# A change to a kernel

A Trainium2 kernel in raw Bass. Each change is traced through the code before it is run; then its result is given, and at the end why.

## The inputs

From the reference program:

~~~python
D_MODEL = 1024
BATCH = 1
SEQ = 256
DEPTH = 2
N_MIXERS = 2
N_CONV_LAYERS = (DEPTH + 1) // 2
N_SSD_LAYERS = DEPTH // 2
RMS_EPS = 1e-6
FFN_RESIDUAL_WEIGHT = 0.5
D_FF = 2816
SC_WIDTH = 3
SSD_EXPAND = 2
D_INNER = SSD_EXPAND * D_MODEL
SSD_HEAD_DIM = 64
SSD_HEADS = D_INNER // SSD_HEAD_DIM
SSD_GROUPS = 8
SSD_HPG = SSD_HEADS // SSD_GROUPS
D_STATE = 128
SSD_CONV_WIDTH = 4
SSD_CONV_DIM = D_INNER + 2 * SSD_GROUPS * D_STATE
SSD_IN_DIM = D_INNER + SSD_CONV_DIM + SSD_HEADS
SSD_CHUNK = 128
N_MEM = 256
XA_HEADS = 4
XA_HEAD_DIM = D_MODEL // XA_HEADS
kernel_name = "hybrid_shortconv_ssd_macaron_memxattn"
~~~

The reference program's inputs, by name, type and shape:

~~~text
x: float32 [1, 256, 1024]
mem: float32 [1, 256, 1024]
ffn_norm: float32 [2, 2, 1024]
ffn_w_gate_up: float32 [2, 2, 1024, 5632]
ffn_w_down: float32 [2, 2, 2816, 1024]
mix_norm: float32 [2, 1024]
conv_w_in: float32 [1, 1024, 3072]
conv_kernel: float32 [1, 3, 1024]
conv_w_out: float32 [1, 1024, 1024]
ssd_w_in: float32 [1, 1024, 6176]
ssd_conv_kernel: float32 [1, 4, 4096]
ssd_conv_bias: float32 [1, 4096]
ssd_dt_bias: float32 [1, 32]
ssd_a_log: float32 [1, 32]
ssd_d_skip: float32 [1, 32]
ssd_gate_norm: float32 [1, 2048]
ssd_w_out: float32 [1, 2048, 1024]
xa_norm: float32 [2, 1024]
xa_mem_norm: float32 [2, 1024]
xa_w_q: float32 [2, 1024, 1024]
xa_w_kv: float32 [2, 1024, 2048]
xa_w_o: float32 [2, 1024, 1024]
final_norm: float32 [1024]
~~~

## The kernel

This version passes the check below. Parts that the changes do not touch are left out, as marked.

~~~python
from contextlib import ExitStack
import numpy as np
import concourse.bass as bass
from concourse import mybir
F32 = mybir.dt.float32
F32R = mybir.dt.float32r
ALU = mybir.AluOpType
ACT = mybir.ActivationFunctionType
AX = mybir.AxisListType
P = 128
SEQ = 256
D_MODEL = 1024
KT = D_MODEL // P
D_FF = 2816
FT = D_FF // P
# ... lines 16 to 18 left out
GROUPS = 8
# ... lines 20 to 23 left out
D_INNER = SSD_HEADS * HD
IT = D_INNER // P
GW = D_INNER // GROUPS
EPS = 1e-6
# ... lines 28 to 30 left out
AHEAD = 3
HALF_W = UNIT_W // 2
X_CHUNKS = [(0, 1), (1, 2), (2, 4), (4, 6), (6, 8)]
N_NORMS = 11
C_GAIN = 0
C_EYE = C_GAIN + N_NORMS * KT
C_CONVK = C_EYE + P
C_SSDK = C_CONVK + KT * 3
# ... lines 39 to 45 left out
C_ALL = C_PICK + SSD_HEADS
# ... lines 47 to 66 left out
def trunk(nc, x_t, mem_t, small, w_gu, w_down, w_conv_in, w_conv_out, w_z, w_xbc, w_dt, w_ssd_out,
# ... lines 68 to 72 left out
    with ExitStack() as ctx:
        def sb(name, shape, dt=F32):
            return ctx.enter_context(nc.sbuf_tensor(name, shape, dt))
# ... lines 76 to 86 left out
        a_hi, a_lo, a_lo_at = a[:, 0], a[:, 1], a_hi_at + 4 * FT * SEQ
# ... lines 88 to 112 left out
        cst = sb("cst", [P, C_ALL])
        ones = sb("ones", [P, P])
# ... lines 115 to 120 left out
        acc = [sb(f"acc{i}", [P, SEQ]) for i in range(2)]
# ... lines 122 to 128 left out
        b_nat = [f32_at(f"b_nat{i}", P, at_ + 4 * UNIT_W) for i, at_ in enumerate((w_hi_at[0], w_lo_at[0]))]
        state = f32_at("state", GW, w_hi_at[2] + 4 * UNIT_W)
        xn = sb("xn", [P, 2, GW])
        xd = sb("xd", [P, 2, GW])
        normed = [t[:, i] for t in (t1_all, t2_all, gate_all, xd) for i in range(2)]
        y_off, xs = t1
# ... lines 135 to 143 stand in the diff
            c0 = UNIT_W + SEQ + i % 2 * 2 * H
            d[n] = raw[:, i // 2, c0:c0 + 2 * H].rearrange("p (c h) -> p c h", c=2)
        a_exp, e_acum, dsd, rest = (sb(n, [P, H]) for n in ("a_exp", "e_acum", "dsd", "rest"))
        da = corr[1][:, :].rearrange("p (c h) -> p c h", c=2)
        tri = cst[:, C_TRI:C_TRI + P]
        bank = [ctx.enter_context(nc.psum_tensor(f"bank{i}", [P, 512], F32)) for i in range(8)]
        mem_in, gain_in, cst_in = sem("mem_in"), sem("gain_in"), sem("cst_in")
        x_in = {k0: sem(f"x_in{k0}") for k0, _ in X_CHUNKS}
# ... lines 152 to 155 left out
        unit_done = sem("unit_done")
        evac = [sem(f"evac{b}") for b in range(4)]
# ... lines 158 to 160 left out
        x_ready = sem("x_ready")
        hhi_ready, h_ready = sem("hhi_ready"), sem("h_ready")
        sq_ready, ssq_step, mem_step = sem("sq_ready"), sem("ssq_step"), sem("mem_step")
# ... lines 164 to 182 left out
        yoff_ready, ysum_ready, rmsy_ready = sem("yoff_ready"), sem("ysum_ready"), sem("rmsy_ready")
        y_done, yo_done, zs_ready, y_ready, ysq_ready, yn_ready = (
            sem(n) for n in ("y_done", "yo_done", "zs_ready", "y_ready", "ysq_ready", "yn_ready"))
# ... lines 186 to 188 left out
        def at_least(eng, s, value):
            if isinstance(value, int) and value <= 0:
                return
            eng.wait_ge(s, value)
# ... lines 193 to 196 left out
        def bank_use(phase, t, banks=4):
# ... lines 198 to 205 left out
                pair_count += KT if name in X_COUNT else units
            if name == "down2":
                pair_first["dt"] = pair_count
                pair_count += 1
# ... lines 210 to 215 stand in the diff
            b, use = bank_use(phase, k)
            return evac[b], use + 1
        FINAL_BANKS = ((2, 3), (5, 6))
        H_FIRST = [KT * b for b in range(LAST_NORM)]
        H_NORMED = 8
        PAIRS = GROUPS * HPG // 2
        DECAY_BANKS = (5, 6, 4, 7)
        def decays_by(s):
# ... lines 224 to 230 stand in the diff
                  "yoff": 12, "square": 13, "root": 14, "yn": 15, "yt": 16, "a_rest": 17}
        due = {}
        for stage, after in STEADY.items():
            for g in range(GROUPS):
                due[stage, TAIL.get(stage, {}).get(g, 4 * g + after)] = g
        block = ctx.enter_context(nc.Block())
        @block.sync
        def _(sp):
            def load(n, src, i=0):
                at_least(sp, lo_ready, n - SLOTS + 1 + SLOTS * i)
                sp.dma_start(raw[:, n % SLOTS, 0:width[n]], src).then_inc(landed[n % SLOTS], 16)
            def load_x(k0, k1):
# ... lines 243 to 255 stand in the diff
                for n in range(SLOTS, 3 * SLOTS):
                    load(n, w[n])
                    if n >= 2 * SLOTS:
                        k0 = 2 * (n - 2 * SLOTS)
                        sp.dma_start(mem[:, k0:k0 + 2, :], mem_t[:, k0:k0 + 2, :]).then_inc(mem_in, 16)
                sp.dma_start(cst[:, C_CONVK:C_ALL], small[:, C_CONVK:C_ALL]).then_inc(cst_in, 16)
# ... lines 262 to 277 left out
            for name, units, _ in PHASES:
# ... lines 279 to 284 left out
                if name == "ssd_out":
                    sp.dma_start(mem[:, :, :], mem_t).then_inc(mem_in, 16)
            for c in range(2):
                cols = slice(c * 512, c * 512 + 512)
                sp.wait_ge(out_ready, c + 1)
                sp.dma_start(out_t[:, 0, cols], final[:, 0, cols]).then_inc(out_landed, 16)
                if c == 0:
                    sp.wait_ge(out_ready_act, 1)
                    sp.dma_start(out_t[:, 1, cols], final[:, 1, cols]).then_inc(out_landed, 16)
            sp.wait_ge(out_landed, 16 * 4)
        @block.scalar
        def _(act):
            def copy(out, in_, scale=1.0):
                return nc.scalar.activation(out, in_, ACT.Copy, scale=scale)
            def split(n, i=0):
                if n >= n_units:
                    return
                s = n % SLOTS
                act.wait_ge(landed[s], 16 * (n // SLOTS + 1) + 16 * i)
                at_least(act, unit_done, n - SLOTS + 1 + SLOTS * i)
                copy(w_hi[s][:, 0:width[n]], raw[:, s, 0:width[n]]).then_inc(hi_ready, 1)
            def norm(b):
                act.wait_ge(spread_done, SS_INDEX[b] + 1)
                spread = bank[4][:, 0:SEQ]
                if b == "mem":
                    copy(rms_mem[:, :], spread).then_inc(rms_ready, 1)
                elif b in (2, 6):
                    copy(rms_k[:, :], spread, HEAD_W ** -0.5).then_inc(rms_ready, 1)
                elif b == NORM_MIX0:
                    nc.scalar.activation(rms_k[:, :], spread, ACT.Square)
                    copy(rms[:, :], spread).then_inc(rms_ready, 1)
                elif b == NORM_MIX1:
                    copy(rms[:, :], spread).then_inc(rms_ready, 1)
                else:
                    copy(rms_k[:, :], spread, 0.5)
                    copy(rms[:, :], spread).then_inc(rms_ready, 1)
            def square(b, k):
                at_least(act, ssq_step, ADDS * b + (max(k - 3, 1) if k >= 3 else 0))
                if k == 1:
                    at_least(act, ss_done, SS_INDEX[b])
                nc.scalar.activation(sq[k % 3][:, :], x[:, k, :], ACT.Square).then_inc(sq_ready, 1)
            def new_h(b, k):
                copy(h_hi[:, k, :], x[:, k, :], gain(b, k)).then_inc(hhi_ready, 1)
            def a_part(j, count, src, signal, i=None):
                act.wait_ge(*signal)
                copy(a_hi[:, j, :], src).then_inc(ahi_ready, 1)
            def corr_copy(b, k, n, i=0):
                act.wait_ge(unit_done, n + 1 + 4 * i)
                copy(corr[k % 2][:, :], bank[b][:, SEQ:]).then_inc(corr_ready, 1)
            def ffn_post(f, u, s, i, out):
                q = s // 2
                act.wait_ge(t_ready, 2 * FT * f + u + 1 + 4 * i)
                if s % 2 == 0:
                    nc.scalar.activation(gate[q][:, :], t1[q][:, :], ACT.Silu).then_inc(silu_ready, 1)
                else:
                    copy(out, t2[q][:, :]).then_inc(ahi_ready, 1)
            def ffn(f):
                n0 = first[f"gu{f}"]
# ... lines 343 to 361 stand in the diff
                    corr_copy(1, 1, n0 + 1)
                    split(n0 + 1 + AHEAD)
                    norm({1: 3, 2: 4, 3: 7}[f])
                    ffn_post(f, 0, 0, 0, None)
                    corr_copy(2, 2, n0 + 2)
                    split(n0 + 2 + AHEAD)
                    ffn_post(f, 1, 1, 0, a_hi[:, 0, :])
# ... lines 369 to 375 stand in the diff
                        ffn_post(f, s - 1, (s - 1) % 4, i, a_hi[:, bass.ds(j, 1), :].rearrange("p a n -> p (a n)"))
                        split(n0 + s + AHEAD, i)
                for s in range(4):
                    u = 4 * (turns - 1) + s
                    corr_copy(s, u, n0 + u)
                    ffn_post(f, u - 1, (s - 1) % 4, 0, a_hi[:, (u - 1) // 2, :])
# ... lines 382 to 384 left out
            def project_out(phase, per_tile):
                n0 = first[phase]
                for k in range(KT):
                    for u in range(per_tile):
                        split(n0 + per_tile * k + u + AHEAD)
# ... lines 390 to 396 stand in the diff
                    act.wait_ge(*x_signal(phase, k))
                    if b <= 7:
                        new_h(b, k)
                    square(b, k)
                    if b == NORM_FINAL:
                        copy(mem[:, k, :], x[:, k, :], gain(b, k)).then_inc(scaled, 1)
            def conv():
                n0 = first["conv_in"]
                for t in range(3 * KT):
# ... lines 406 to 408 left out
                    if t % 3 == 2:
                        b, use = bank_use("conv_in", t)
                        act.wait_ge(evac[b], use + 1)
                        copy(a_hi[:, t // 3, :], t2[t // 3 % 2][:, :]).then_inc(ahi_ready, 1)
                project_out("conv_out", 1)
            def attention(layer):
                n0 = first[f"q{layer}"]
                for s in range(24):
# ... lines 417 to 424 left out
                    for h in range(HEADS):
                        if s == 11 + 2 * h:
                            act.wait_ge(max_ready, HEADS * layer + h + 1)
                            for tt in range(2):
                                nc.scalar.activation(probs[h][:, tt, :], bank[5][:, tt * 256:tt * 256 + 256], ACT.Exp,
                                                     bias=neg_mx[:, tt:tt + 1], accum_out=tot[:, tt:tt + 1]).then_inc(exp_ready, 1)
                        if s == 19 + 2 * h:
                            o_part(layer, h)
                    if s < KT:
                        if s + 2 < KT:
                            new_mem(layer, s + 2)
                        b, use = bank_use(f"q{layer}", s)
                        act.wait_ge(evac[b], use + 1)
                        copy(a_hi[:, KT + s, :], t2[s % 2][:, :]).then_inc(ahi_ready, 1)
                    elif s < 2 * KT:
                        b, use = bank_use(f"k{layer}", s - KT)
                        act.wait_ge(evac[b], use + 1)
                        copy(k_hi[:, s - KT, :], gate[s % 2][:, :]).then_inc(kv_hi, 1)
                    elif s % 2:
                        act.wait_ge(unit_done, n0 + s + 1)
                        c = (s - 2 * KT) // 2
                        for mt in range(2):
                            copy(v_hi[:, mt, c * 256:c * 256 + 256], bank[2 * (c % 2) + mt][:, 0:256],
                                 rms_mem_n[:, mt:mt + 1]).then_inc(kv_hi, 1)
# ... lines 449 to 459 left out
            def o_part(layer, h):
                act.wait_ge(o_done, HEADS * layer + h + 1)
                copy(a_hi[:, 2 * h:2 * h + 2, :], bank[7][:, 0:512].rearrange("p (a n) -> p a n", a=2)).then_inc(ohi_ready, 1)
# ... lines 463 to 467 left out
            def evict_z(c):
                act.wait_ge(unit_done, first["z"] + 4 * c + 4)
                for tt in range(2):
                    b = 2 * (c % 2) + tt
                    copy(z[:, tt, c * 512:c * 512 + 512], bank[b][:, :], rms_n[:, tt:tt + 1]).then_inc(evac[b], 1)
            def normed_hi(k):
                act.wait_ge(normed_ready, k + 1)
                copy(a_hi[:, H_NORMED + k, :], normed[k]).then_inc(nhi_ready, 1)
            def ssd():
# ... lines 477 to 480 left out
                for s in range(16):
                    split(nz + s + AHEAD)
                    if s == 2:
                        norm(NORM_MIX1)
                        act.wait_ge(dt_x, 1)
                        nc.scalar.activation(d["e"][:, :, :], d["abs"][:, :, :], ACT.Exp, scale=-1.0).then_inc(dt_e, 1)
                        nc.scalar.activation(a_exp[:, :], cst[:, C_ALOG:C_ALOG + H], ACT.Exp).then_inc(dt_e, 1)
# ... lines 488 to 491 left out
                    if s == 4:
# ... lines 493 to 495 left out
                        copy(rows[0:2 * H, :], acc[0][0:2 * H, :]).then_inc(row_lo, 1)
                        nc.scalar.activation(e_acum[:, :], d["nacum"][:, 1, :], ACT.Exp, scale=-1.0).then_inc(acum_exp, 1)
# ... lines 498 to 507 left out
                for t in range(SSD_STEPS):
# ... lines 509 to 511 left out
                    if ("a_rest", t) in due:
                        g = due["a_rest", t]
                        act.wait_ge(yt_done, g + 1)
                        for u in range(2):
                            j = 2 * g + u
                            copy(a_hi[:, j, :], bank[5][:, u * SEQ:u * SEQ + SEQ], col(C_GATE, j)).then_inc(yhi_ready, 1)
                    if G < GROUPS:
                        act.wait_ge(unit_done, nx + t + 1)
                        at_least(act, xbc_ready, t - 1)
                        nc.scalar.activation(acc[t % 2][:, :], bank[q][:, 0:SEQ], ACT.Identity, bias=col(C_SSDB, t),
                                             scale=col(C_SSDK, 4 * t + 3)).then_inc(conv_begun, 1)
                    if 0 < t <= 4 * GROUPS:
                        silu_xbc(*divmod(t - 1, 4))
                    if ("state", t) in due:
# ... lines 526 to 528 left out
                        copy(state, bank[4][:, 0:GW]).then_inc(st_ready, 1)
# ... lines 530 to 550 left out
                    if ("zs", t) in due:
                        g = due["zs", t]
                        at_least(act, y_ready, g)
                        nc.scalar.activation(zs[:, :, :], z[:, :, g * GW:g * GW + GW], ACT.Silu).then_inc(zs_ready, 1)
# ... lines 555 to 566 stand in the diff
                    new_h(OUT_NORM["ssd_out"], k)
                    square(OUT_NORM["ssd_out"], k)
            def silu_xbc(G, q):
                b, use = bank_use("xbc", q)
                act.wait_ge(evac[b], use + G + 1)
                if q == 0:
                    at_least(act, cb_done, 2 * G)
                elif q == 1:
                    at_least(act, yo_done, G - 2)
                else:
# ... lines 577 to 582 stand in the diff
            nc.scalar.dma_start(raw[:, 0, HALF_W:UNIT_W], w_gu[0][0][:, HALF_W:UNIT_W]).then_inc(landed[0], 16)
            def half_split(n, part):
                if part == 0:
                    act.wait_ge(half_in[n], 16)
# ... lines 587 to 590 left out
            act.wait_ge(gain_in, 16)
            for k in range(KT):
                if k in x_in:
                    act.wait_ge(x_in[k], 16)
                new_h(0, k)
                if k in (0, 1):
                    half_split(0, k)
                if k in (3, 5):
                    half_split(1, (k - 3) // 2)
            split(2)
# ... lines 601 to 608 stand in the diff
            copy(pick[:, :], cst[:, C_PICK:C_PICK + SSD_HEADS]).then_inc(consts, 1)
            attention(0)
            ffn(1)
            ffn(2)
# ... lines 613 to 617 left out
            for c in range(2):
                cols = slice(c * 512, c * 512 + 512)
                copy(final[:, 1, cols], bank[FINAL_BANKS[1][c]][:, :], rms_n[:, 1:2]).then_inc(out_ready_act, 1)
# ... lines 621 to 623 left out
        def _(dve):
            chain = [0]
            def step(ins):
                chain[0] += 1
                ins.then_inc(dve_step, 1)
                dve.wait_ge(dve_step, chain[0])
            def tt(out, a, b, op=ALU.mult):
                return nc.vector.tensor_tensor(out, a, b, op)
# ... lines 632 to 635 left out
            def split(n, i=0):
                if n >= n_units:
                    return
                s = n % SLOTS
                dve.wait_ge(hi_ready, n + 1 + SLOTS * i)
                rest_of(w_lo[s][:, 0:width[n]], raw[:, s, 0:width[n]], w_hi[s][:, 0:width[n]]).then_inc(lo_ready, 1)
# ... lines 642 to 644 left out
            def inverse_root(r, v, sums, w, share):
                i32 = mybir.dt.int32
                step(nc.vector.tensor_scalar(v, sums, share, EPS, ALU.mult, ALU.add))
                step(nc.vector.tensor_scalar(r.bitcast(i32), v.bitcast(i32), -0.5, float(0x5f3759df), ALU.mult, ALU.add))
                for i in range(3):
                    step(stt(w, r, -0.5, v))
                    step(tt(w, w, r))
                    ins = stt(r, w, 1.5, r, op0=ALU.add)
                    if i < 2:
                        step(ins)
                return ins
            def norm(b, out=None):
                dve.wait_ge(ss_done, SS_INDEX[b] + 1)
                inverse_root((rms_n if out is None else out)[:, :], var_n[:, :], bank[4][:, 256:260].rearrange("p (a b) -> p a b", a=2)[:, :, 0],
                             root_n[:, :], 1.0 / D_MODEL).then_inc(rms_n_ready, 1)
            def ffn_sum(f, u, s, i, j):
                q = s // 2
                b, use = bank_use(f"gu{f}", u)
                dve.wait_ge(corr_ready, pair_first[f"gu{f}"] + u + 1 + 4 * i)
                if s % 2 == 0:
                    at_least(dve, silu_ready, FT * f + j - 1)
                else:
                    at_least(dve, a_ready, FFN_A[f] + j - 1)
                out = t1[q] if s % 2 == 0 else t2[q]
                tt(out[:, :], bank[b][:, 0:SEQ], corr[s % 2][:, :], ALU.add).then_inc(evac[b], 1)
            def ffn_mult(f, u, s, i, j):
                q = s // 2
                b, use = bank_use(f"gu{f}", u)
                dve.wait_ge(evac[b], use + 1 + i)
                if s % 2 == 0:
                    tt(t1[q][:, :], t1[q][:, :], rms[:, :]).then_inc(t_ready, 1)
                else:
                    dve.wait_ge(silu_ready, FT * f + j + 1)
                    tt(t2[q][:, :], t2[q][:, :], gate[q][:, :]).then_inc(t_ready, 1)
            def ffn_unit(f, u, s, i, j):
                ffn_sum(f, u, s, i, j)
                ffn_mult(f, u, s, i, j)
                split(first[f"gu{f}"] + u + AHEAD, i)
            def ffn(f):
                n0 = first[f"gu{f}"]
# ... lines 685 to 704 stand in the diff
                    ffn_mult(f, 0, 0, 0, 0)
                    ffn_sum(f, 2, 2, 0, 1)
                    ffn_mult(f, 1, 1, 0, 0)
# ... lines 708 to 714 stand in the diff
                    ffn_unit(f, 4 * (turns - 1) + s, s, 0, 2 * (turns - 1) + s // 2)
                if f == 0:
                    norm("mem", rms_mem_n)
                project_out(f"down{f}", 2, 2, rms_k)
            def project_out(phase, per_tile, banks, scale):
                n0 = first[phase]
                for k in range(KT):
# ... lines 722 to 728 stand in the diff
                        step(tt(acc[k % 2][:, :], acc[k % 2][:, :], scale[:, :]))
                        tt(x[:, k, :], x[:, k, :], acc[k % 2][:, :], ALU.add).then_inc(x_ready, 1)
                    elif scale is not None:
                        dve.wait_ge(unit_done, n0 + k + 1)
                        tt(acc[k % 2][:, :], bank[b][:, 0:SEQ], scale[:, :]).then_inc(evac[b], 1)
                        dve.wait_ge(evac[b], use + 1)
                        tt(x[:, k, :], x[:, k, :], acc[k % 2][:, :], ALU.add).then_inc(x_ready, 1)
                    else:
                        dve.wait_ge(unit_done, n0 + k + 1)
                        tt(x[:, k, :], bank[b][:, 0:SEQ], x[:, k, :], ALU.add).then_inc(evac[b], 1)
# ... lines 739 to 744 left out
            def conv():
                n0 = first["conv_in"]
                for t in range(3 * KT):
# ... lines 748 to 753 left out
                    b, use = bank_use("conv_in", t)
                    dve.wait_ge(unit_done, n0 + t + 1)
                    if q == 0:
                        tt(t1[0][:, :], bank[b][:, 0:SEQ], rms_k[:, :]).then_inc(evac[b], 1)
                        if t:
                            split(n0 + t + AHEAD)
                        dve.wait_ge(evac[b], use + 1)
                    elif q == 1:
                        tt(padded[:, 2:2 + SEQ], bank[b][:, 0:SEQ], t1[0][:, :]).then_inc(evac[b], 1)
                        if t > 1:
                            split(n0 + t + AHEAD)
                        dve.wait_ge(evac[b], use + 1)
# ... lines 766 to 768 left out
                    else:
                        at_least(dve, a_ready, CONV_A + j - 1)
                        tt(t2[j % 2][:, :], bank[b][:, 0:SEQ], acc[0][:, :]).then_inc(evac[b], 1)
                        split(n0 + t + AHEAD)
                project_out("conv_out", 1, 4, rms)
            def softmax_max(layer, h):
# ... lines 775 to 778 left out
                nc.vector.tensor_scalar(neg_mx[:, :], mx[:, :], -1.0, None, ALU.mult).then_inc(max_ready, 1)
            def softmax_norm(layer, h):
                dve.wait_ge(exp_ready, 2 * (HEADS * layer + h) + 2)
                step(nc.vector.reciprocal(inv_tot[:, :], tot[:, :]))
                for t in range(2):
                    nc.vector.tensor_scalar(probs[h][:, t, :], probs[h][:, t, :], inv_tot[:, t:t + 1], None,
                                            ALU.mult).then_inc(probs_ready, 1)
# ... lines 786 to 788 left out
            def o_part(layer, h):
                dve.wait_ge(ohi_ready, HEADS * layer + h + 1)
                rest_of(a_lo[:, 2 * h:2 * h + 2, :], bank[7][:, :].rearrange("p (a n) -> p a n", a=2),
                        a_hi[:, 2 * h:2 * h + 2, :]).then_inc(o_ready, 1)
            def attention(layer):
                n0 = first[f"q{layer}"]
                for s in range(24):
# ... lines 796 to 807 left out
                    if s < KT:
                        dve.wait_ge(unit_done, n0 + s + 1)
                        b, use = bank_use(f"q{layer}", s)
                        at_least(dve, a_ready, Q_A[layer] + s - 1)
                        tt(t2[s % 2][:, :], bank[b][:, 0:SEQ], rms_k[:, :]).then_inc(evac[b], 1)
# ... lines 813 to 855 left out
            def dt_chain():
                dve.wait_ge(dt_e, 2)
                nc.vector.tensor_scalar(d["u"][:, :, :], d["e"][:, :, :], 1.0, None, ALU.add).then_inc(dt_u, 1)
# ... lines 859 to 869 left out
            def acum_chain():
                dve.wait_ge(acum_done, 1)
                nc.vector.tensor_scalar(d["nacum"][:, :, :], bank[7][:, 256:256 + 2 * H].rearrange("p (c h) -> p c h", c=2),
                                        -1.0, None, ALU.mult).then_inc(acum_ready, 1)
                dve.wait_ge(acum_ready, 1)
                tt(rest[:, :], bank[7][:, 256 + 2 * H:256 + 3 * H], d["nacum"][:, 0, :], ALU.add).then_inc(acum_ready, 1)
                dve.wait_ge(row_hi, 1)
                rest_of(acc[0][:, :], bank[7][:, 0:SEQ], rows[:, :]).then_inc(row_rest, 1)
                dve.wait_ge(row_lo, 1)
                rest_of(rows[H:2 * H, :], acc[0][H:2 * H, :], rows[H:2 * H, :]).then_inc(rows_ready, 1)
# ... lines 880 to 889 left out
            def ssd():
# ... lines 891 to 893 left out
                tt(acc[1][:, :], bank[7][:, 0:SEQ], corr[0][:, :], ALU.add).then_inc(dt_sum, 1)
# ... lines 895 to 918 left out
                for t in range(SSD_STEPS):
                    G, q = divmod(t, 4)
                    if ("a_rest", t) in due:
                        g = due["a_rest", t]
                        dve.wait_ge(yhi_ready, 2 * g + 2)
                        for u in range(2):
                            j = 2 * g + u
                            stt(a_lo[:, j, :], bank[5][:, u * SEQ:u * SEQ + SEQ], col(C_GATE, j),
                                a_hi[:, j, :].bitcast(F32), op1=ALU.subtract).then_inc(yt_ready, 1)
                    if ("yoff", t) in due:
# ... lines 929 to 933 left out
                        if g >= LATE:
                            dve.wait_ge(yoff_ready, g + 1)
                            dve.wait_ge(y_added, g + 1)
                            tt(y[g % 2][:, 1, :], y[g % 2][:, 1, :], y_off, ALU.add).then_inc(ysum_ready, 1)
                            dve.wait_ge(ysum_ready, g + 1)
                            dve.wait_ge(zs_ready, g + 1)
# ... lines 940 to 954 stand in the diff
                        o = acc[t % 2]
                        for w in range(3):
                            late = 3 - w
                            ins = stt(o[:, late:SEQ], bank[q][:, 0:SEQ - late], col(C_SSDK, 4 * t + w), o[:, late:SEQ], op1=ALU.add)
                            if w < 2:
                                step(ins)
                            else:
                                ins.then_inc(evac[q], 1)
                    if t < SSD_UNITS and q == 3:
                        split(nx + t + AHEAD)
                    if ("y_add", t) in due:
# ... lines 966 to 969 left out
                        tt(y[g % 2][:, :, :], bank[7][:, :].rearrange("p (a n) -> p a n", a=2), xd[:, :, :], ALU.add).then_inc(y_added, 1)
# ... lines 971 to 990 left out
                for k in range(KT):
                    dve.wait_ge(unit_done, nx + SSD_UNITS + k + 1)
                    b, use = bank_use("ssd_out", k)
                    tt(x[:, k, :], bank[b][:, k // 4 * SEQ:k // 4 * SEQ + SEQ], x[:, k, :], ALU.add).then_inc(evac[b], 1)
                    split(nx + SSD_UNITS + k + AHEAD)
                    new_h(OUT_NORM["ssd_out"], k)
            nc.vector.memset(ones[:, :], 1.0).then_inc(ones_set, 1)
# ... lines 998 to 1005 left out
            dve.wait_ge(gain_in, 16)
            for k in range(KT):
                if k in x_in:
                    dve.wait_ge(x_in[k], 16)
# ... lines 1010 to 1027 left out
            for c in range(2):
                cols = slice(c * 512, c * 512 + 512)
                nc.vector.tensor_scalar(final[:, 0, cols], bank[FINAL_BANKS[0][c]][:, :], rms_n[:, 0:1], None, ALU.mult).then_inc(out_ready, 1)
        @block.gpsimd
        def _(pool):
            steps = [0]
            chain = [0]
            def add_squares(b):
                for k in range(1, KT - 1):
                    pool.wait_ge(sq_ready, KT * b + k + 1)
# ... lines 1038 to 1040 left out
                    nc.gpsimd.tensor_tensor(ssq[:, :], first_term[:, :], sq[k % 3][:, :], ALU.add).then_inc(ssq_step, 1)
            def mem_square(i):
                pool.wait_ge(mem_step, 2 * i)
                src = mem[:, bass.ds(i - 1, 1), :].rearrange("p a n -> p (a n)")
                nc.gpsimd.tensor_tensor(mem_sq[:, :], src, src, ALU.mult).then_inc(mem_step, 1)
                pool.wait_ge(mem_step, 2 * i + 1)
                nc.gpsimd.tensor_tensor(mem_ssq[:, :], mem_ssq[:, :], mem_sq[:, :], ALU.add).then_inc(mem_step, 1)
            def a_part(j, count, src):
                pool.wait_ge(ahi_ready, count + 1)
                nc.gpsimd.tensor_tensor(j(a_lo), src, j(a_hi).bitcast(F32), ALU.subtract).then_inc(a_ready, 1)
# ... lines 1051 to 1064 left out
                project_out(f"down{f}")
            def project_out(phase):
                add_squares(OUT_NORM[phase])
            def attention(layer):
# ... lines 1069 to 1082 stand in the diff
                    step(nc.gpsimd.tensor_tensor(w, w, r, ALU.mult))
                    step(nc.gpsimd.tensor_scalar(w, w, -0.5, 1.5, ALU.mult, ALU.add))
                    step(nc.gpsimd.tensor_tensor(r, w, r, ALU.mult), rmsy_ready if i == 2 else pool_step)
            def ssd():
                for k in range(KT):
# ... lines 1088 to 1108 stand in the diff
            for k in range(KT):
                a_part(lambda t, k=k: t[:, k, :], CONV_A + k, t2[k % 2][:, :])
            project_out("conv_out")
            attention(0)
# ... lines 1113 to 1118 left out
        def _(pe):
            def mm(out, lhs, rhs, start, stop, check=False):
                return nc.tensor.matmul(out, lhs, rhs, start=start, stop=stop, skip_group_check=check)
# ... lines 1122 to 1133 left out
            def half(out, k):
                return out[:, k // 4 * SEQ:k // 4 * SEQ + SEQ]
            def unit(n, out, blocks, k0, r, start, stop, i=0, ready=None, check=False, part=None):
# ... lines 1137 to 1144 left out
                if k == blocks - 1:
                    ins.then_inc(unit_done, 1)
            def pair_unit(n, out, blocks, k0, r, start, stop, i=0, ready=None, part=None):
# ... lines 1148 to 1151 left out
                if ks[-1] == blocks - 1:
                    ins.then_inc(unit_done, 1)
            def half_units():
                for t, part in ((0, range(4)), (1, range(4)), (0, range(4, 6)), (1, range(4, 6)), (0, range(6, KT)), (1, range(6, KT))):
# ... lines 1156 to 1160 left out
                    if part[-1] == KT - 1:
                        ins.then_inc(unit_done, 1)
            def opening(one_unit, name, b):
# ... lines 1164 to 1181 left out
                one_unit(first[name] + 3, free(name, 3), KT, 0, h, True, True)
            def norm_sums(b):
                at_least(pe, rms_ready, SS_INDEX[b])
                if b == "mem":
                    pe.wait_ge(mem_step, 2 * KT + 2)
# ... lines 1187 to 1197 stand in the diff
                source = rms_mem_n if b == "mem" else rms_n
                for t in range(2):
                    ins = nc.tensor.transpose(bank[4][:, t * P:t * P + P], source[:, t:t + 1].broadcast_to((P, P)), cst[:, C_EYE:C_EYE + P])
                ins.then_inc(spread_done, 1)
            def free(phase, t, banks=4, i=0):
                b, use = bank_use(phase, t, banks)
                at_least(pe, evac[b], use + i)
                return bank[b]
            def ffn(f):
# ... lines 1207 to 1214 left out
                half = FT // 2
                def pair(i, ready):
                    for t in range(2):
                        out = free(name, t, 2, i)
                        for u in range(2):
                            pair_unit(n0 + 2 * t + u, out, half, u * half, a, u == 0, u == 1, i, ready if t == 0 else None)
                if f == 0:
                    norm_sums("mem")
# ... lines 1223 to 1230 stand in the diff
                    unit(first[name] + t, free(name, t), KT, 0, h, True, True)
            def scores(h):
                for t in range(2):
                    for k in range(2):
                        lq = slice(t * P, t * P + P)
# ... lines 1236 to 1255 left out
            def natural_unit(n, outs, k0, l_hi, l_lo, start, stop, ready=None):
# ... lines 1257 to 1266 left out
                ins.then_inc(unit_done, 1)
# ... lines 1268 to 1300 left out
            def output_tile(layer, t, k0, k1):
# ... lines 1302 to 1311 left out
                if k1 == KT:
                    ins.then_inc(unit_done, 1)
            def wait_v(layer, h):
                for mt in range(2):
                    vb, use = bank_use(f"v{layer}", 2 * h + mt)
# ... lines 1317 to 1347 left out
            def ssd():
# ... lines 1349 to 1352 left out
                for s in range(16):
# ... lines 1354 to 1369 left out
                    if s == 3:
# ... lines 1371 to 1374 left out
                        mm(bank[7][:, 256 + 2 * H:256 + 3 * H], ones[:, :], da[:, 0, 0:H], True, True).then_inc(acum_done, 1)
# ... lines 1376 to 1379 left out
                for t in range(SSD_STEPS):
# ... lines 1381 to 1393 left out
                    if 0 <= g < GROUPS and q == 0:
# ... lines 1395 to 1403 left out
                        nc.tensor.transpose(bank[6][:, 256:384], act_xbc[0][:, 0:P], cst[:, C_EYE:C_EYE + P]).then_inc(cb_done, 1)
                    if t == SSD_UNITS:
                        second_halves(range(1), range(KT - 2))
                    if ("yt", t) in due:
                        g = due["yt", t]
                        pe.wait_ge(yn_ready, 2 * g + 2)
# ... lines 1410 to 1417 left out
                    if ("y", t) in due:
# ... lines 1419 to 1423 left out
                        mm(bank[4][:, 0:GW], b_nat[g % 2], xs, True, True).then_inc(state_done, 1)
# ... lines 1425 to 1432 left out
                    if ("yo", t) in due:
                        g = due["yo", t]
                        pe.wait_ge(st_ready, g + 1)
                        mm(bank[4][:, 256:512], c_t[g % 3][:, P:2 * P], state, True, True).then_inc(yo_done, 1)
                    g = G - 1
                    if 0 <= g < GROUPS and q == 1:
                        pe.wait_ge(xbc_ready, 4 * g + 4)
                        at_least(pe, yt_ready, 2 * (g - 2))
                        for c in range(2):
                            for u in range(2):
                                ins = nc.tensor.transpose(bank[5][:, c * 256 + u * P:c * 256 + u * P + P],
                                                          act_xbc[2 + u][:, c * P:c * P + P], cst[:, C_EYE:C_EYE + P])
                        ins.then_inc(xt_done, 1)
                second_halves(range(1, 3), range(KT - 2))
# ... lines 1447 to 1453 stand in the diff
            project("conv_in", NORM_MIX0, 3 * KT)
            for t in range(KT):
                unit(first["conv_out"] + t, free("conv_out", t), KT, 0, a, True, True,
                     ready=(a_ready, CONV_A) if t == 0 else None)
# ... lines 1458 to 1469 left out
            for b in FINAL_BANKS[0]:
                pe.wait_ge(evac[b], uses["down3"][b])
# ... lines 1472 to 1492 left out
def kernel(**inputs):
# ... lines 1494 to 1501 left out
    ones = np.ones((P, P), np.float32)
# ... lines 1503 to 1505 left out
    small = np.concatenate([
# ... lines 1507 to 1538 left out
~~~

## The check

Each version is built for the chip and then run in the instruction-level simulator with its race detector on. The run must end, and the outputs must be finite and agree with the reference within bounds. A version can fail by a data race, a semaphore race, a deadlock, NaN or inf, wrong values, a read of memory that it has not written, or a refusal by the build. The simulator fills memory that was never written with NaN and refuses most reads of bytes that still belong to an earlier tile. The race detector takes semaphore waits and drains, with what follows from them, as order. Queue order serves between TensorE's matmuls and transposes, except in the row-tile case below; on another engine it does not order a compute instruction's write after an earlier compute instruction's read, whatever the distance. It also counts as data races, when nothing orders them, two engines on one PSUM bank and 32-partition quadrant, reads included; two matmuls from different row tiles of one tiling mode into one bank and quadrant; and two Pool instructions in which different Q7 cores both read or both write the same 16 partitions, the cores being counted from each operand's start partition. A wait on an engine's compute instruction covers its earlier compute instructions. Most reads of SBUF or PSUM bytes last written under another tensor's name are refused, padding included.

## Change 1, to the kernel above

~~~diff
--- before.py
+++ after.py
@@ -135,9 +135,9 @@
         y = [t2_all, sb("y1", [P, 2, GW])]
         sq_y, zs = sq[2], gate_all
         mem_sq, mem_ssq = acc
-        var_y, rms_y = sb("var_y", [P, 2]), sb("rms_y", [P, 2])
-        rms_n, rms_mem_n, var_n, root_n, sum_y, root_y = (
-            sb(n, [P, 2]) for n in ("rms_n", "rms_mem_n", "var_n", "root_n", "sum_y", "root_y"))
+        var_y, rms_y, sum_y = (sb(n, [P, 2, 2]) for n in ("var_y", "rms_y", "sum_y"))
+        rms_n, rms_mem_n, var_n, root_n = (sb(n, [P, 2]) for n in ("rms_n", "rms_mem_n", "var_n", "root_n"))
+        root_y = sb("root_y", [P, 2, 2])
         H = SSD_HEADS
         d = {n: sb("dt_" + n, [P, 2, H]) for n in ("sp", "nacum")}
         for i, n in enumerate(("x", "abs", "e", "u", "ln", "c", "inv")):
@@ -210,6 +210,7 @@
         OUT_NORM = {"down0": 1, "conv_out": 2, "o0": 3, "down1": 4, "down2": 5, "ssd_out": 6, "o1": 7, "down3": 8}
         SS_INDEX = {0: 0, "mem": 1, 1: 2, 2: 3, 3: 4, 4: 5, 5: 6, 6: 7, 7: 8, 8: 9}
         ADDS = KT - 2
+        LAST_TILE = ("down3", KT - 1)
         def x_signal(phase, k):
             if phase in X_COUNT:
                 return x_ready, X_COUNT[phase] + k + 1
@@ -224,7 +225,7 @@
             return 0 if s < 5 else min(PAIRS, s - 4 if s < 12 else 2 * s - 15)
         SSD_UNITS = 4 * GROUPS + KT
         SSD_STEPS = SSD_UNITS + 2
-        LATE = 5
+        LATE, LAST_ROOT = 5, 7
         TAIL = {"y": {7: 35}, "zs": {7: 36}, "state": {7: 36}, "y_add": {7: 36}, "yo": {6: 34, 7: 36}, "yoff": {6: 35, 7: 37},
                 "square": {6: 36, 7: 38}, "root": {6: 37, 7: 38}, "yn": {5: 34, 6: 37, 7: 38}, "yt": {5: 35, 6: 38, 7: 39}, "a_rest": {5: 36, 6: 39, 7: 40}}
         STEADY = {"cb": 4, "xt": 5, "b_nat": 5, "m0": 5, "m1": 6, "xn": 6, "y": 9, "zs": 9, "state": 10, "y_add": 10, "yo": 11,
@@ -243,13 +244,13 @@
                 sp.dma_start(x[:, k0:k1, :], x_t[:, k0:k1, :]).then_inc(x_in[k0], 16)
             def load_start(w):
                 load_x(0, 1)
-                sp.dma_start(cst[:, 0:C_EYE], small[:, 0:C_EYE]).then_inc(gain_in, 16)
                 load_x(1, 2)
                 load_x(2, 4)
                 sp.dma_start(raw[:, 1, 0:HALF_W], w[1][:, 0:HALF_W]).then_inc(half_in[1], 16)
                 load_x(4, 6)
                 load_x(6, 8)
                 sp.dma_start(raw[:, 1, HALF_W:UNIT_W], w[1][:, HALF_W:UNIT_W]).then_inc(landed[1], 16)
+                sp.wait_ge(x_in[2], 16)
                 for n in range(2, SLOTS):
                     load(n, w[n])
                 sp.dma_start(cst[:, C_EYE:C_CONVK], small[:, C_EYE:C_CONVK]).then_inc(eye_in, 16)
@@ -343,19 +344,29 @@
                 turns = FT // 2
                 if f == 0:
                     corr_copy(0, 0, n0)
+                    square(0, 4)
+                    split(4)
+                    square(0, 5)
                     corr_copy(1, 1, n0 + 1)
-                    split(n0 + 1 + AHEAD)
+                    square(0, 6)
+                    split(5)
+                    square(0, 7)
                     act.wait_ge(evac[0], 1)
                     corr_copy(2, 2, n0 + 2)
-                    split(n0 + 2 + AHEAD)
+                    split(6)
                     act.wait_ge(evac[1], 1)
                     corr_copy(3, 3, n0 + 3)
                     nc.scalar.activation(tot[:, 0:1], ones[:, 0:1], ACT.Silu)
-                    split(n0 + 3 + AHEAD)
                     norm(0)
+                    split(7)
                     ffn_post(f, 0, 0, 0, None)
                     ffn_post(f, 1, 1, 0, a_hi[:, 0, :])
                     ffn_post(f, 2, 2, 0, None)
+                    for u in range(4, 8):
+                        corr_copy(u % 4, u, n0 + u)
+                        ffn_post(f, u - 1, (u - 1) % 4, 0, a_hi[:, (u - 1) // 2, :])
+                        if u > 4:
+                            split(u + AHEAD)
                 else:
                     split(n0 + AHEAD)
                     corr_copy(0, 0, n0)
@@ -369,7 +380,7 @@
                     corr_copy(3, 3, n0 + 3)
                     ffn_post(f, 2, 2, 0, None)
                     split(n0 + 3 + AHEAD)
-                with act.Fori(1, turns - 1) as i:
+                with act.Fori(1 if f else 2, turns - 1) as i:
                     for s in range(4):
                         corr_copy(s, s, n0 + s, i)
                         j = 2 * i + (s - 1) // 2
@@ -390,7 +401,7 @@
                     if phase == "down0" and k == 1:
                         norm("mem")
                     b = OUT_NORM[phase]
-                    if per_tile == 2:
+                    if per_tile == 2 and (phase, k) != LAST_TILE:
                         corr_copy(k % 2, k, n0 + 2 * k + 1)
                     if phase[0] == "o" and k == 0:
                         nc.scalar.activation(tot[:, 0:1], ones[:, 0:1], ACT.Silu)
@@ -555,12 +566,12 @@
                     if ("square", t) in due:
                         g = due["square", t]
                         act.wait_ge(y_ready, g + 1)
-                        at_least(act, rmsy_ready, g)
+                        at_least(act, rmsy_ready, g - 1)
                         for c in range(2):
                             if g or c:
                                 act.wait_ge(ysq_ready, 2 * g + c)
                             nc.scalar.activation(sq_y[:, :], y[g % 2][:, c, :], ACT.Square,
-                                                 accum_out=sum_y[:, c:c + 1]).then_inc(ysq_ready, 1)
+                                                 accum_out=sum_y[:, g % 2, c:c + 1]).then_inc(ysq_ready, 1)
                 for k in range(KT):
                     split(nx + SSD_UNITS + k + AHEAD)
                     act.wait_ge(*x_signal("ssd_out", k))
@@ -577,6 +588,7 @@
                     at_least(act, xt_done, G)
                 out = c_t[G % 3] if q == 1 else act_xbc[q]
                 nc.scalar.activation(out, acc[q % 2][:, :], ACT.Silu).then_inc(xbc_ready, 1)
+            nc.scalar.dma_start(cst[:, 0:C_EYE], small[:, 0:C_EYE]).then_inc(gain_in, 16)
             nc.scalar.dma_start(raw[:, 0, 0:HALF_W], w_gu[0][0][:, 0:HALF_W]).then_inc(half_in[0], 16)
             act.wait_ge(ones_set, 1)
             copy(corr[0][:, 0:P], ones[:, :])
@@ -601,8 +613,7 @@
             for k in range(3):
                 square(0, k)
             split(3)
-            for k in range(3, KT):
-                square(0, k)
+            square(0, 3)
             ffn(0)
             conv()
             act.wait_ge(cst_in, 16)
@@ -685,20 +696,25 @@
                 turns = FT // 2
                 split(n0 + AHEAD)
                 ffn_sum(f, 0, 0, 0, 0)
-                ffn_sum(f, 1, 1, 0, 0)
                 if f == 0:
-                    split(n0 + 1 + AHEAD)
+                    split(4)
+                    ffn_sum(f, 1, 1, 0, 0)
+                    split(5)
                     ffn_sum(f, 2, 2, 0, 1)
-                    split(n0 + 2 + AHEAD)
+                    norm(0)
+                    split(6)
                     ffn_sum(f, 3, 3, 0, 1)
-                    norm(0)
-                    split(n0 + 3 + AHEAD)
+                    split(7)
                     dve.wait_ge(rms_ready, SS_INDEX[0] + 1)
-                    ffn_mult(f, 0, 0, 0, 0)
-                    ffn_mult(f, 1, 1, 0, 0)
-                    ffn_mult(f, 2, 2, 0, 1)
-                    ffn_mult(f, 3, 3, 0, 1)
+                    for u in range(4):
+                        ffn_mult(f, u, u, 0, u // 2)
+                    for u in range(4, 8):
+                        ffn_sum(f, u, u % 4, 0, u // 2)
+                        ffn_mult(f, u, u % 4, 0, u // 2)
+                        if u > 4:
+                            split(u + AHEAD)
                 else:
+                    ffn_sum(f, 1, 1, 0, 0)
                     norm({1: 3, 2: 4, 3: 7}[f])
                     split(n0 + 1 + AHEAD)
                     dve.wait_ge(rms_ready, SS_INDEX[{1: 3, 2: 4, 3: 7}[f]] + 1)
@@ -708,7 +724,7 @@
                     split(n0 + 2 + AHEAD)
                     ffn_mult(f, 2, 2, 0, 1)
                     ffn_unit(f, 3, 3, 0, 1)
-                with dve.Fori(1, turns - 1) as i:
+                with dve.Fori(1 if f else 2, turns - 1) as i:
                     for s in range(4):
                         ffn_unit(f, s, s, i, 2 * i + s // 2)
                 for s in range(4):
@@ -722,7 +738,12 @@
                     if per_tile == 2:
                         split(n0 + 2 * k + AHEAD)
                     b, use = bank_use(phase, k, banks)
-                    if per_tile == 2:
+                    if (phase, k) == LAST_TILE:
+                        dve.wait_ge(unit_done, n0 + 2 * k + 2)
+                        tt(acc[k % 2][:, :], bank[b][:, 0:SEQ], scale[:, :]).then_inc(evac[b], 1)
+                        dve.wait_ge(evac[b], use + 1)
+                        tt(x[:, k, :], x[:, k, :], acc[k % 2][:, :], ALU.add).then_inc(x_ready, 1)
+                    elif per_tile == 2:
                         dve.wait_ge(corr_ready, pair_first[phase] + k + 1)
                         tt(acc[k % 2][:, :], bank[b][:, 0:SEQ], corr[k % 2][:, :], ALU.add).then_inc(evac[b], 1)
                         dve.wait_ge(evac[b], use + 1)
@@ -940,15 +961,15 @@
                             tt(y[g % 2][:, :, :], y[g % 2][:, :, :], zs[:, :, :]).then_inc(y_ready, 1)
                     if t < SSD_UNITS and q != 3:
                         split(nx + t + AHEAD)
-                    if ("root", t) in due and due["root", t] >= LATE:
+                    if ("root", t) in due and due["root", t] >= LAST_ROOT:
                         g = due["root", t]
                         dve.wait_ge(ysq_ready, 2 * g + 2)
-                        inverse_root(rms_y[:, :], var_y[:, :], sum_y[:, :], root_y[:, :], 1.0 / GW).then_inc(rmsy_ready, 1)
+                        inverse_root(rms_y[:, g % 2, :], var_y[:, g % 2, :], sum_y[:, g % 2, :], root_y[:, g % 2, :], 1.0 / GW).then_inc(rmsy_ready, 1)
                     if ("yn", t) in due:
                         g = due["yn", t]
                         dve.wait_ge(rmsy_ready, g + 1)
                         for c in range(2):
-                            nc.vector.tensor_scalar(y[g % 2][:, c, :], y[g % 2][:, c, :], rms_y[:, c:c + 1], None,
+                            nc.vector.tensor_scalar(y[g % 2][:, c, :], y[g % 2][:, c, :], rms_y[:, g % 2, c:c + 1], None,
                                                     ALU.mult).then_inc(yn_ready, 1)
                     if G < GROUPS:
                         dve.wait_ge(conv_begun, t + 1)
@@ -1069,14 +1090,14 @@
                 for k in range(KT):
                     a_part(lambda t, k=k: t[:, KT + k, :], Q_A[layer] + k, t2[k % 2][:, :])
                 project_out(f"o{layer}")
-            def inverse_root_y():
+            def inverse_root_y(g):
                 def step(ins, done=pool_step):
                     ins.then_inc(done, 1)
                     if done is pool_step:
                         chain[0] += 1
                         pool.wait_ge(pool_step, chain[0])
-                r, v, w = rms_y[:, :], var_y[:, :], root_y[:, :]
-                step(nc.gpsimd.tensor_scalar(v, sum_y[:, :], 1.0 / GW, EPS, ALU.mult, ALU.add))
+                r, v, w = (t[:, g % 2, :] for t in (rms_y, var_y, root_y))
+                step(nc.gpsimd.tensor_scalar(v, sum_y[:, g % 2, :], 1.0 / GW, EPS, ALU.mult, ALU.add))
                 step(nc.gpsimd.tensor_scalar(r.bitcast(mybir.dt.int32), v.bitcast(mybir.dt.int32), -0.5, float(0x5f3759df), ALU.mult, ALU.add))
                 for i in range(3):
                     step(nc.gpsimd.tensor_tensor(w, v, r, ALU.mult))
@@ -1088,21 +1109,19 @@
                     pool.wait_ge(nhi_ready, k + 1)
                     nc.gpsimd.tensor_tensor(a_lo[:, H_NORMED + k, :], normed[k], a_hi[:, H_NORMED + k, :].bitcast(F32), ALU.subtract).then_inc(nh_ready, 1)
                 for t in range(SSD_STEPS):
-                    if ("yoff", t) in due:
+                    if ("yoff", t) in due and due["yoff", t] < LATE:
                         g = due["yoff", t]
-                        if g >= LATE:
-                            continue
                         pool.wait_ge(yoff_ready, g + 1)
                         pool.wait_ge(y_added, g + 1)
                         nc.gpsimd.tensor_tensor(y[g % 2][:, 1, :], y[g % 2][:, 1, :], y_off, ALU.add).then_inc(ysum_ready, 1)
                         pool.wait_ge(ysum_ready, g + 1)
                         pool.wait_ge(zs_ready, g + 1)
                         nc.gpsimd.tensor_tensor(y[g % 2][:, :, :], y[g % 2][:, :, :], zs[:, :, :], ALU.mult).then_inc(y_ready, 1)
-                    if ("root", t) in due and due["root", t] < LATE:
+                    if ("root", t) in due and due["root", t] < LAST_ROOT:
                         g = due["root", t]
                         pool.wait_ge(ysq_ready, 2 * g + 2)
-                        at_least(pool, yn_ready, 2 * g)
-                        inverse_root_y()
+                        at_least(pool, yn_ready, 2 * (g - 1))
+                        inverse_root_y(g)
                 project_out("ssd_out")
             add_squares(0)
             ffn(0)
@@ -1187,11 +1206,13 @@
                     terms = [mem_ssq]
                 else:
                     pe.wait_ge(ssq_step, ADDS * (b + 1))
-                    pe.wait_ge(sq_ready, KT * (b + 1))
                     terms = [ssq, sq[(KT - 1) % 3]]
-                for t in range(2):
-                    for i, term in enumerate(terms):
-                        ins = mm(bank[4][:, 256 + 2 * t:258 + 2 * t], term[:, t * P:t * P + P], ones[:, 0:2], i == 0, i == len(terms) - 1)
+                for i, term in enumerate(terms):
+                    if i == 1:
+                        pe.wait_ge(sq_ready, KT * (b + 1))
+                    for t in range(2):
+                        ins = mm(bank[4][:, 256 + 2 * t:258 + 2 * t], term[:, t * P:t * P + P], ones[:, 0:2],
+                                 i == 0 and t == 0, i == len(terms) - 1, check=True)
                 ins.then_inc(ss_done, 1)
             def norm_spread(b):
                 pe.wait_ge(rms_n_ready, SS_INDEX[b] + 1)
@@ -1223,8 +1244,14 @@
                 pair(0, (a_ready, FFN_A[f]))
                 if f == 0:
                     norm_spread("mem")
-                with pe.Fori(1, KT // 2) as i:
+                with pe.Fori(1, KT // 2 if f < 3 else KT // 2 - 1) as i:
                     pair(i, None)
+                if f == 3:
+                    for t in range(KT - 2, KT):
+                        out = free(name, t, 2)
+                        for u in range(2):
+                            one_unit = pair_unit if t == KT - 2 else unit
+                            one_unit(n0 + 2 * t + u, out, half, u * half, a, u == 0, u == 1)
             def project(name, b, tiles=KT, extra=None):
                 opening(unit, name, b)
                 for t in range(4, tiles):
@@ -1447,7 +1474,7 @@
                 second_halves(range(3), range(KT - 2, KT))
                 second_halves(range(3, KT), range(KT))
             pe.wait_ge(ones_set, 1)
-            for i in range(5):
+            for i in range(11):
                 mm(bank[7][:, 0:SEQ], ones[:, :], ones[:, 0:1].broadcast_to((P, SEQ)), True, True)
             ffn(0)
             project_conv = first["conv_in"]
~~~

### Trace

**1. The hunks in order.**
- Buffers: `sum_y`, `var_y`, `rms_y`, `root_y` become `[P, 2, 2]`, indexed by `g % 2`.
- Names: `LAST_TILE = ("down3", 7)` and `LAST_ROOT = 7`.
- SP: the gain DMA leaves this queue, and a wait on `x_in[2]` comes before loads 2 and 3.
- ACT `ffn(0)`: squares 4 to 7 move inside, splits 4 to 7 come early, units 4 to 7 are unrolled, and `Fori` starts at 2.
- ACT `project_out`: no `corr_copy` for the last tile.
- ACT square stage: waits `rmsy_ready` at g-1.
- ACT start: issues the gain DMA and squares only 0 to 3.
- DVE `ffn(0)`: reordered and unrolled to match. The last tile reads one bank half.
- DVE root: only g=7.
- Pool: roots 0 to 6, with `continue` removed.
- PE: `norm_sums` has term outermost and one start. The tail of down3 is unrolled with `unit` for tile 7. There are eleven warm-up matmuls.

**2. Start DMAs.** Does anyone read gains before they land? `act.wait_ge(gain_in, 16)` and `dve.wait_ge(gain_in, 16)` remain, and one DMA increments that semaphore by 16. `x_in` has keys 0, 1, 2, 4, 6, so `x_in[2]` exists. Its DMA is issued on SP before the wait, and it waits on nothing. Closed.

**3. ACT squares among the unit work.** Square k waits `ssq_step` at 1, 1, 2, 3, 4 for k=3..7. Pool begins with `add_squares(0)`, and its add k needs `sq_ready` k+1. Square 7 needs add 4, which needs square 4. No loop there.

Could PE need square 7 before unit 1 is done? Square 7 stands after `corr_copy(1, 1, n0 + 1)`, which waits `unit_done` 2. The place of `norm_sums(0)` in `opening` is left out. `half_units` interleaves units 0 and 1 and finishes both in its last two parts. Nothing printed puts the sums inside it.

**4. The opening as an exchange of waits.**
- ACT: corr 0, split 4, corr 1, split 5, square 7, wait `evac[0]` 1, corr 2, split 6, wait `evac[1]` 1, corr 3, norm(0), split 7.
- DVE: split 3, sum 0, split 4, sum 1, split 5, sum 2, norm(0), split 6, sum 3, split 7, wait `rms_ready` 1.

Split 4 needs `unit_done` 1 and the second landing in slot 0. That load waits `lo_ready` 1, given by DVE's split 0. Split 7 needs `unit_done` 4, which corr 3 already awaited.

DVE `norm(0)` waits `ss_done` 1, which needs square 7; ACT passes square 7 with only `unit_done` 2. ACT `norm(0)` waits `spread_done`, which needs `rms_n_ready` 1, and DVE raises it before split 6 and sum 3.

Could PE run so far ahead of the spread that it needs split 7? The old ACT order had only units up to 6 split before its `norm(0)`, and the old kernel ran, so the spread comes no later than after unit 6. In the new order units 3 to 6 find their splits and `evac[0..2]` without ACT's norm. Closed.

**5. Reuse of `corr` and the t buffers.** Corr 2 overwrites `corr[0]` after `evac[0]` 1, and corr 3 overwrites `corr[1]` after `evac[1]` 1. At u=4 ACT overwrites `corr[0]`, last read by sum 2. `ffn_post(f, 2, ...)` has waited `t_ready` 3, and mult 2 follows sums 0 to 3 on DVE, so a wait on it covers all four. At u=6, post 4 had waited `t_ready` 5, after sum 4. At u=7, post 5 covers sum 5.

DVE sum 4 rewrites `t1[0]` after `silu_ready` 1. Sum 5 rewrites `t2[0]` after `a_ready` 1. Sums 6 and 7 wait for 2. Mult 5 waits `silu_ready` 3, given by post 4 at ACT's u=5 before split 8, which DVE wants only after mult 5. Closed.

**6. The loop from 2.** After the unroll, splits 8, 9, 10 are done. At i=2, s=0, `split(n0 + 3, 2)` is unit 11, the next one. `corr_copy(0, 0, n0, 2)` waits `unit_done` 9. The post of u=-1 waits `t_ready` 8 and writes a_hi j = 4-1 = 3, which is unit 7's row. Last trip i=9 treats units 36 to 39, and the python tail treats 40 to 43. DVE has the same counts: sum with i=2 waits `corr_ready` 9. For n=8, `landed[0]` must reach 48, the third load of the slot. Closed.

**7. `norm_sums`.** The first matmul has start, columns 256:258. The Trainium skill's PSUM page says a first matmul clears written bits over the whole bank in the quadrants written. So t=1, without start, overwrites columns 258:260, and the second terms add in both. For "mem", one term gives a start at t=0 and an overwrite at t=1. `check=True` skips the group check.

The first term reads `ssq` after all six adds. The last square is read only after the moved `sq_ready` wait. Could someone still read bank 4? `rms_ready` at `SS_INDEX[b]` covers the previous spread copy and, through `rms_n_ready`, DVE's read. Only square 7 was dropped from the earlier order, and the tiles before it read banks 0 to 3 in the printed projections. Reuse of `ssq` and `sq[1]` follows `ss_done`, attached to the last matmul. Closed.

**8. Last tile of down3.** The loop runs i=1, 2, tiles 2 to 5. Tiles 6 and 7 follow with four units in order, n0+12 to n0+15. Tile 7 takes bank 1 with `free(name, 7, 2)`, the same use as before. `unit` is `pair_unit`'s peer in `opening`, with the same arguments. Its body is left out, but its outputs in `conv_in` and `conv_out` are read as `bank[b][:, 0:SEQ]`, the whole sum.

DVE waits `unit_done` n0+16, reads that half times `rms_k`, raises evac, waits for it, and adds to x. `acc[1]` was read by the tile 5 add; tile 6's wait on its evac covers that add. `corr_ready` misses its last increment, and down3 is the last pair phase, so no later wait counts it. Closed.

**9. Double-buffered roots.** Square g overwrites `sum_y` slot g%2, read by root g-2; `rmsy_ready` g-1 is root g-2's last step. Root g writes `rms_y`, read by yn g-2; `yn_ready` 2(g-1) counts exactly yn 0 to g-2. That wait also orders Pool's own earlier final step, since yn awaited it. `sq_y` reuse keeps its `ysq_ready` waits.

Root 7 on DVE reuses slot 1 after yn 5. Its first write is to `var_y`, last touched by Pool's root 5, awaited by yn 5 as `rmsy_ready` 6. Its write to `rms_y` comes after a `dve_step` wait that covers yn 5's reads.

Can both engines' increments of `rmsy_ready` mix? Root 6 is Pool's, value 7. DVE's yn 6 at t=37 waits 7 before root 7 at t=38 gives 8. Closed.

**10. Handover and `continue`.** Root 6 falls at t=37, where yoff 7 also is. The old `continue` would have skipped it, and the new condition does not. Pool's root 6 needs `ysq_ready` 14, from ACT's square 6 at t=36, which needs `y_ready` 7 from DVE's yoff 6 at t=35. ACT's a_rest 5 at t=36 needs yt 5, after yn 5 at t=34, after Pool root 5, which needs square 5 at t=33. DVE's yoff 7 at t=37 precedes yn 6 and needs zs 7 from t=36. No cycle.

**11. Warm-up matmuls.** All write bank 7 on one engine from `ones`, after `ones_set`. Closed.

**12. Weighing.** No fault was found. The riskiest new access is ACT's `corr_copy` at u=4 into `corr[0]`, closed by post 2's wait on `t_ready`. The remaining doubt is the left-out body of `opening`, where the sums' place decides whether the exchange in step 4 can stall. The forecast is a pass.

Verdict before the run: it passes the check (chance of passing: 85 in 100).

### Result

The version passed the check. It also gave the right result on a Trainium2 chip.

## Why change 1 passed

A near version deadlocked:

~~~text
DeadlockException: Deadlock detected!
simulate(): machine quiescent with 22 timeline(s) still parked — deadlock:
  core 0 I-11525: parked on SemWait { wait: SyncWait { sync_type: semaphore, id: 201, ant_name: Some("yn_ready"), wait_mode: sem_ge_imm, wait_value: Some(14), wait_reg: None }, receive_overhead_ns: 12 }
  core 0 I-13437: parked on SemWait { wait: SyncWait { sync_type: semaphore, id: 118, ant_name: Some("lo_ready"), wait_mode: sem_ge_reg, wait_value: None, wait_reg: Some("SP_tmp_720") }, receive_overhead_ns: 0 }
[cut]
~~~

From that version to this one:

~~~diff
--- before.py
+++ after.py
@@ -1110,8 +1110,6 @@
                     nc.gpsimd.tensor_tensor(a_lo[:, H_NORMED + k, :], normed[k], a_hi[:, H_NORMED + k, :].bitcast(F32), ALU.subtract).then_inc(nh_ready, 1)
                 for t in range(SSD_STEPS):
-                    if ("yoff", t) in due:
+                    if ("yoff", t) in due and due["yoff", t] < LATE:
                         g = due["yoff", t]
-                        if g >= LATE:
-                            continue
                         pool.wait_ge(yoff_ready, g + 1)
                         pool.wait_ge(y_added, g + 1)
@@ -1215,5 +1213,5 @@
                     for t in range(2):
                         ins = mm(bank[4][:, 256 + 2 * t:258 + 2 * t], term[:, t * P:t * P + P], ones[:, 0:2],
-                                 i == 0, i == len(terms) - 1, check=True)
+                                 i == 0 and t == 0, i == len(terms) - 1, check=True)
                 ins.then_inc(ss_done, 1)
             def norm_spread(b):
~~~

The weakest place is the handover of the late roots on Pool. `LAST_ROOT` is 7, so Pool takes root 6, and `TAIL` puts it at t=37, together with yoff 7.

The near version still had `if g >= LATE: continue` in the yoff block. At t=37, g is 7, so the `continue` left the trip before the root test. Root 6 never ran and `rmsy_ready` stopped at 6. DVE's `("yn", t)` for g=6 waits `rmsy_ready` 7, and PE's yt for g=6 waits `yn_ready` 2 * 6 + 2 = 14. The message prints that value at I-11525. The `lo_ready` wait of I-13437 is likely downstream: DVE, stopped at yn 6, makes no further splits.

Here `if ("yoff", t) in due and due["yoff", t] < LATE:` skips only the yoff work, so trip 37 goes on to root 6.

The other differing line, the start flag in `norm_sums`, has no part in the deadlock. With `i == 0` alone, the start at t=1 would clear the written bits of columns 256:258, and the second term at t=0 would overwrite the first term's sum instead of adding to it; `i == 0 and t == 0` avoids that, as step 7 traced.

The kernel before the change also had the `continue`. There Pool took only roots 0 to 4, at t = 14 to 30, while the late yoffs fall at 32, 35 and 37, so it skipped nothing. Even now only t=37 collides: root 5 is at 34.

The rule is from the code: Python's `continue` drops the rest of the trip.

The trace in hindsight. Step 10 decided it: "Root 6 falls at t=37, where yoff 7 also is", and the old `continue` would have skipped it. The near version's `yn_ready` 14 confirms this. Step 12 named the `corr[0]` reuse as riskiest, which the runs do not single out. 

Step 4 rested on the left-out body of `opening` and on the old kernel running. Step 7 leaned on the printed projections, and step 8 on the unseen body of `unit`. The pass settles, for this build, that the opening does not stall, that the sums are ordered, and that tile 7's whole sum arrives in the half that DVE reads. The chip run also gave the right result.

To carry over. When a change gives a loop more blocks to execute on late trips, check every `continue` above them against the schedule: list the trips where it fires and what else is due on those trips.
